# A change to a kernel

A Trainium2 kernel in Tile. Each change is traced through the code before it is run; then its result is given, and at the end why.

## The inputs

From the reference program:

~~~python
D_MODEL = 1024
BATCH = 1
SEQ = 1024
DEPTH = 1
HEAD_DIM = 64
SWA_HEADS = 8
SWA_KV_HEADS = 2
SWA_WINDOW = 128
DSA_HEADS = 8
DSA_KV_RANK = 128
IDX_HEADS = 8
IDX_DIM = 64
IDX_TOPK_MAX = 256
DSA_QBLOCK = 128
REL_BUCKETS = 32
REL_MAX_DIST = 128
N_SELF_HEADS = SWA_HEADS + DSA_HEADS
MEM_LEN = 256
MEM_HEADS = 4
MEM_HEAD_DIM = D_MODEL // MEM_HEADS
D_FF = 4 * D_MODEL
DN_ALPHA = (2.0 * DEPTH) ** 0.25
DN_BETA = (8.0 * DEPTH) ** -0.25
LN_EPS = 1e-5
NEG_INF = -1e30
IN_SPLITS = (SWA_HEADS * HEAD_DIM,
             SWA_KV_HEADS * HEAD_DIM,
             SWA_KV_HEADS * HEAD_DIM,
             DSA_HEADS * HEAD_DIM,
             DSA_KV_RANK,
             IDX_HEADS * IDX_DIM,
             IDX_DIM,
             IDX_HEADS)
D_IN = sum(IN_SPLITS)
MIX_WIDTH = (SWA_HEADS + DSA_HEADS) * HEAD_DIM
kernel_name = "hybrid_swa_sink_dsa_deepnorm_block"
~~~

The reference program's inputs, by name, type and shape:

~~~text
x: float32 [1, 1024, 1024]
mem: float32 [1, 256, 1024]
ln_emb_g: float32 [1024]
ln_emb_b: float32 [1024]
w_in: float32 [1, 1024, 1992]
b_in: float32 [1, 1992]
swa_sinks: float32 [1, 8]
dsa_kv_norm_g: float32 [1, 128]
dsa_w_uk: float32 [1, 8, 128, 64]
dsa_w_uv: float32 [1, 8, 128, 64]
idx_k_ln_g: float32 [1, 64]
idx_k_ln_b: float32 [1, 64]
rel_bias: float32 [32, 16]
w_o: float32 [1, 1024, 1024]
b_o: float32 [1, 1024]
ln1_g: float32 [1, 1024]
ln1_b: float32 [1, 1024]
xa_wq: float32 [1, 1024, 1024]
xa_bq: float32 [1, 1024]
xa_wkv: float32 [1, 1024, 2048]
xa_bkv: float32 [1, 2048]
xa_wo: float32 [1, 1024, 1024]
xa_bo: float32 [1, 1024]
ln2_g: float32 [1, 1024]
ln2_b: float32 [1, 1024]
w_up: float32 [1, 1024, 4096]
b_up: float32 [1, 4096]
w_down: float32 [1, 4096, 1024]
b_down: float32 [1, 1024]
ln3_g: float32 [1, 1024]
ln3_b: float32 [1, 1024]
~~~

## The kernel

This version passes the check below.

~~~python
import math
from contextlib import ExitStack
import concourse.bass as bass
import concourse.tile as tile
from concourse import mybir
from concourse._compat import with_exitstack
from concourse.masks import make_identity
F32 = mybir.dt.float32
F32R = mybir.dt.float32r
BF = mybir.dt.bfloat16
I32 = mybir.dt.int32
AF = mybir.ActivationFunctionType
OP = mybir.AluOpType
AX = mybir.AxisListType
T, D, M = 1024, 1024, 256
P = 128
KT = D // P
NB = T // P
H = 8
TOPK = 256
EPS = 1e-5
NEG = -1e30
ALPHA = 2.0 ** 0.25
BUCKETS = 32
@with_exitstack
def kernel_body(ctx: ExitStack, tc: tile.TileContext, x, mem, ln_emb_g, ln_emb_b, w_in, b_in,
                      swa_sinks, dsa_kv_norm_g, dsa_w_uk, dsa_w_uv, idx_k_ln_g, idx_k_ln_b, rel_bias,
                      w_o, b_o, ln1_g, ln1_b, xa_wq, xa_bq, xa_wkv, xa_bkv, xa_wo, xa_bo, ln2_g, ln2_b,
                      w_up, b_up, w_down, b_down, ln3_g, ln3_b, bucket_rows, out):
    nc = tc.nc
    PE, ACT, DVE, POOL, SP = nc.tensor, nc.scalar, nc.vector, nc.gpsimd, nc.sync
    x, mem, out = x[0], mem[0], out[0]
    w_in, w_o, xa_wq, xa_wkv, xa_wo, w_up, w_down = (w[0] for w in (w_in, w_o, xa_wq, xa_wkv, xa_wo, w_up, w_down))
    dsa_w_uk, dsa_w_uv = dsa_w_uk[0], dsa_w_uv[0]
    def pool(name, bufs=1, **kw):
        return ctx.enter_context(tc.tile_pool(name=name, bufs=bufs, **kw))
    def sub_pool(name, side=None):
        st = ExitStack()
        kw = {} if side is None else {"side": side}
        return st, st.enter_context(tc.tile_pool(name=name, bufs=1, reuse_waits="tile", **kw))
    pers = pool("pers")
    dram = pool("dram", space=bass.MemoryType.DRAM)
    def psum_pool(name):
        st = ExitStack()
        return st, st.enter_context(tc.tile_pool(name=name, bufs=1, space=bass.MemoryType.PSUM, reuse_waits="tile"))
    pst, psum = psum_pool("psa")
    def f(ap):
        return ap.bitcast(F32)
    def row_src(v, off, n, parts=P):
        return bass.AP(tensor=v.tensor, offset=v.offset + off, ap=[[0, parts], [1, n]])
    def rows(pl, v, off, n, tag="row", bufs=3):
        r = pl.tile([P, n], F32, name="row", tag=tag, bufs=bufs)
        SP.dma_start(r, row_src(v, off, n))
        return r
    def mm(o, a, b, start, stop):
        PE.matmul(o, a, b, start=start, stop=stop)
    def mm3(o, pairs, first=True, last=True):
        n = len(pairs)
        for i, (ah, al, bh, bl) in enumerate(pairs):
            mm(o, ah, bh, first and i == 0, False)
            mm(o, ah, bl, False, False)
            mm(o, al, bh, False, last and i == n - 1)
    ident = pers.tile([P, P], F32)
    make_identity(nc, ident)
    neg_half = pers.tile([P, 1], F32)
    DVE.memset(neg_half, -0.5)
    def rstd_of(pl, var, n=1, scale=1.0):
        r = pl.tile([P, n], F32, name="rstd", bufs=4)
        DVE.tensor_scalar(r, var, scale, EPS, op0=OP.mult, op1=OP.add)
        POOL.tensor_tensor(out=r, in0=r, in1=neg_half[:, 0:1].to_broadcast([P, n]), op=OP.pow)
        return r
    def norm_rows(pl, src, o, g, b, width):
        ch = (width + 511) // 512
        st = pl.tile([P, ch, 6], F32, name="bst", bufs=3)
        for c in range(ch):
            DVE.bn_stats(st[:, c], src[:, c * 512:min(width, c * 512 + 512)])
        mv = pl.tile([P, 2], F32, name="mv", bufs=3)
        DVE.bn_aggr(mv, st)
        r = rstd_of(pl, mv[:, 1:2])
        DVE.scalar_tensor_tensor(o, src, mv[:, 0:1], g, op0=OP.subtract, op1=OP.mult)
        DVE.scalar_tensor_tensor(o, o, r[:, 0:1], b, op0=OP.mult, op1=OP.add)
    pw = pool("pw", side="right")
    def wload(src, r0, nk, c0, nc_, pool_only=False):
        h = pw.tile([P, nk, nc_], F32R, name="wh", bufs=2)
        l = pw.tile([P, nk, nc_], F32R, name="wl", bufs=2)
        step = min(nk, 1024 // nc_)
        for k in range(0, nk, step):
            raw = pw.tile([P, step, nc_], F32, name="wr", bufs=2)
            r = r0 + k * P
            SP.dma_start(raw, src[r:r + step * P, c0:c0 + nc_].rearrange("(k p) c -> p k c", p=P))
            if pool_only:
                POOL.tensor_scalar(h[:, k:k + step], raw, 1.0, 1.0, op0=OP.mult, op1=OP.mult)
            else:
                ACT.activation(h[:, k:k + step], raw, AF.Copy)
            POOL.tensor_tensor(out=l[:, k:k + step], in0=raw, in1=f(h[:, k:k + step]), op=OP.subtract)
        return h, l
    NCOL = 77
    colst = pers.tile([P, NCOL], F32)
    sinkn = pers.tile([P, 8], F32)
    iwt = pers.tile([P, NB, 8], F32)
    ast, pa = sub_pool("pa")
    cT = pa.tile([P, 2, T], F32R)
    SCO = {}
    o0 = 0
    for n in range(2, NB):
        SCO[n] = o0
        o0 += (n + 1) * P
    xst, px = sub_pool("px")
    xT = px.tile([P, KT, 2, T], F32R)
    st0, p0 = sub_pool("p0")
    x0_d = dram.tile([NB, P, D], F32)
    kT_d = dram.tile([KT, P, M], F32)
    vwo_d = dram.tile([D, D], F32)
    va_d = dram.tile([NB, P, P], F32)
    ik_d = dram.tile([2, 64, T], F32)
    ka_d = dram.tile([2, 2, 64, T], F32)
    qa_d = dram.tile([H, 2, 64, T], F32)
    qb_d = dram.tile([H, 2, 64, T], F32)
    kb_d = dram.tile([H, 2, 64, T], F32)
    o_d = dram.tile([8, 2, P, T], F32)
    bias_d = dram.tile([2, 8, P, 384], F32)
    brow_d = dram.tile([2, 8, 384], F32)
    cr = p0.tile([NCOL, P], F32)
    for j0, v, off, n in ((0, b_in, 0, 5), (5, b_in, 768, 4), (9, b_in, 1408, 4), (13, xa_bq, 0, 8),
                          (21, xa_bkv, 0, 8), (29, b_up, 0, 32), (61, ln_emb_g, 0, 8), (69, ln_emb_b, 0, 8)):
        SP.dma_start(cr[j0:j0 + n], bass.AP(tensor=v.tensor, offset=v.offset + off, ap=[[P, n], [1, P]]))
    cv = p0.tile([8, P], F32)
    SP.dma_start(cv, bass.AP(tensor=xa_bkv.tensor, offset=xa_bkv.offset + D, ap=[[P, 8], [1, P]]))
    colv = pers.tile([P, 8], F32)
    def tables():
        pc = psum.tile([P, 512], F32, name="tr", bufs=3)
        PE.transpose(pc[:, :NCOL], cr, ident[:NCOL, :NCOL])
        PE.transpose(pc[:, 128:136], cv, ident[:8, :8])
        DVE.tensor_copy(colst, pc[:, :NCOL])
        DVE.tensor_copy(colv, pc[:, 128:136])
    C_QA, C_KA, C_QB, C_IQ, C_XQ, C_XK, C_UP, C_EG, C_EB = 0, 4, 5, 9, 13, 21, 29, 61, 69
    def bias_rows():
        tab = p0.tile([BUCKETS, 16], F32, name="tab")
        SP.dma_start(tab, rel_bias)
        oneh = p0.tile([BUCKETS, P + 1], F32, name="oneh")
        SP.dma_start(oneh, bucket_rows)
        SP.dma_start(sinkn, row_src(swa_sinks, 0, 8))
        DVE.tensor_scalar(sinkn, sinkn, -1.0, None, op0=OP.mult)
        for gidx in range(2):
            pb = psum.tile([P, 512], F32, name="mm", bufs=2)
            mm(pb[:8, :P + 1], tab[:, gidx * 8:gidx * 8 + 8], oneh, True, True)
            br = p0.tile([8, 384], F32, name="br", bufs=2)
            DVE.memset(br, NEG)
            if gidx == 0:
                DVE.tensor_copy(br[:, P:2 * P], pb[:8, :P])
            else:
                far = p0.tile([8, 1], F32, name="far")
                DVE.tensor_copy(far, pb[:8, P:P + 1])
                DVE.memset(br[:, 0:P], 0.0)
                DVE.tensor_scalar(br[:, P:2 * P], pb[:8, :P], far, None, op0=OP.subtract)
            SP.dma_start(brow_d[gidx], br)
            SP.dma_start(bias_d[gidx], bass.AP(tensor=brow_d.tensor, offset=brow_d[gidx].offset, ap=[[384, 8], [0, P], [1, 384]]))
    def bias_tile(pl, gidx, h, nh, bufs=2):
        bt = pl.tile([P, nh, 256], F32, name="bt%d" % gidx, bufs=bufs)
        s = bias_d[gidx, h]
        SP.dma_start(bt, bass.AP(tensor=s.tensor, offset=s.offset + 127, ap=[[383, P], [384 * P, nh], [1, 256]]))
        return bt
    xin = []
    def load_x(tb):
        xi = p0.tile([P, D], F32, name="xin", bufs=4)
        SP.dma_start(xi, x[tb * P:(tb + 1) * P])
        xin.append(xi)
    def norm_x(tb):
        st = p0.tile([P, 2, 6], F32, name="bst", bufs=3)
        for c in range(2):
            DVE.bn_stats(st[:, c], xin[tb][:, c * 512:c * 512 + 512])
        mv = p0.tile([P, 2], F32, name="mv", bufs=3)
        DVE.bn_aggr(mv, st)
        r = rstd_of(p0, mv[:, 1:2])
        nm = p0.tile([P, 1], F32, name="nm", bufs=3)
        DVE.tensor_scalar(nm, mv[:, 0:1], r[:, 0:1], -1.0, op0=OP.mult, op1=OP.mult)
        xn = p0.tile([P, D], F32, name="xn", bufs=6)
        ACT.activation(xn, xin[tb], AF.Identity, scale=r[:, 0:1], bias=nm[:, 0:1])
        SP.dma_start(x0_d[tb], xn)
        return xn
    for tb in range(6):
        load_x(tb)
    tables()
    TW = 328
    TC = ((0, 640, 128), (128, 1280, 128), (256, 1920, 72))
    traw = p0.tile([P, KT, TW], F32)
    btok = p0.tile([P, TW], F32)
    for d0, s0, n in TC:
        SP.dma_start(traw[:, :, d0:d0 + n], w_in[:, s0:s0 + n].rearrange("(k p) c -> p k c", p=P))
        SP.dma_start(btok[:, d0:d0 + n], row_src(b_in, s0, n))
    th = p0.tile([P, KT, TW], F32R)
    tl = p0.tile([P, KT, TW], F32R)
    for k in range(0, KT, 4):
        ACT.activation(th[:, k:k + 4], traw[:, k:k + 4], AF.Copy)
        POOL.tensor_tensor(out=tl[:, k:k + 4], in0=traw[:, k:k + 4], in1=f(th[:, k:k + 4]), op=OP.subtract)
    gk = rows(p0, dsa_kv_norm_g, 0, P, tag="row2")
    gi = rows(p0, idx_k_ln_g, 0, 64, tag="row2")
    bi = rows(p0, idx_k_ln_b, 0, 64, tag="row2")
    def tok_cols(tb):
        p = psum.tile([P, 512], F32, name="mm", bufs=2)
        mm3(p[:, :TW], [(xT[:, k, 0, tb * P:tb * P + P], xT[:, k, 1, tb * P:tb * P + P], th[:, k], tl[:, k])
                        for k in range(KT)])
        tk = p0.tile([P, TW], F32, name="tk", bufs=2)
        DVE.tensor_tensor(out=tk, in0=p[:, :TW], in1=btok, op=OP.add)
        SP.dma_start(va_d[tb], tk[:, 0:P])
        DVE.tensor_scalar(iwt[:, tb], tk[:, 320:328], 8.0 ** -0.5, None, op0=OP.mult)
        sq = p0.tile([P, P], F32, name="sq", bufs=2)
        ss = p0.tile([P, 1], F32, name="ss", bufs=2)
        ACT.activation(sq, tk[:, P:2 * P], AF.Square, accum_out=ss)
        r = rstd_of(p0, ss, 1, 1.0 / P)
        ci = p0.tile([P, P + 64], F32, name="ci", bufs=2)
        DVE.scalar_tensor_tensor(ci[:, 0:P], tk[:, P:2 * P], r[:, 0:1], gk, op0=OP.mult, op1=OP.mult)
        norm_rows(p0, tk[:, 256:320], ci[:, P:P + 64], gi, bi, 64)
        pt = psum.tile([P, 512], F32, name="lg", bufs=3)
        PE.transpose(pt[:, 0:P], ci[:, 0:P], ident)
        PE.transpose(pt[0:64, P:2 * P], ci[:, P:P + 64], ident)
        h = cT[:, 0, tb * P:tb * P + P]
        ACT.activation(h, pt[:, 0:P], AF.Copy)
        DVE.tensor_tensor(out=cT[:, 1, tb * P:tb * P + P], in0=pt[:, 0:P], in1=f(h), op=OP.subtract)
        ikt = p0.tile([64, 2, P], F32R, name="ikt", bufs=2)
        ACT.activation(ikt[:, 0], pt[0:64, P:2 * P], AF.Copy)
        DVE.tensor_tensor(out=ikt[:, 1], in0=pt[0:64, P:2 * P], in1=f(ikt[:, 0]), op=OP.subtract)
        SP.dma_start(ik_d[:, :, tb * P:tb * P + P].rearrange("l p t -> p l t"), f(ikt))
    def x_half(half, xns):
        for k in range(KT):
            p = psum.tile([P, 4, P], F32, name="tr", bufs=3)
            for i in range(4):
                PE.transpose(p[:, i], xns[i][:, k * P:(k + 1) * P], ident)
            t = p0.tile([P, 512], F32, name="xt", bufs=2)
            ACT.activation(t, p.rearrange("p i q -> p (i q)"), AF.Identity, scale=colst[:, C_EG + k:C_EG + k + 1],
                           bias=colst[:, C_EB + k:C_EB + k + 1])
            h = xT[:, k, 0, half * 512:half * 512 + 512]
            ACT.activation(h, t, AF.Copy)
            DVE.tensor_tensor(out=xT[:, k, 1, half * 512:half * 512 + 512], in0=t, in1=f(h), op=OP.subtract)
    for tb in (6, 7):
        load_x(tb)
    x_half(0, [norm_x(tb) for tb in range(4)])
    xns = [norm_x(tb) for tb in range(4, 8)]
    for tb in range(4):
        tok_cols(tb)
    x_half(1, xns)
    for tb in range(4, 8):
        tok_cols(tb)
    bias_rows()
    st0.close()
    HALVES = ((0, 512), (512, 512))
    pm = pool("pm", side="right", reuse_waits="tile")
    sst, psc = sub_pool("psc", "right")
    sc = psc.tile([P, o0], F32)
    fst, pf = sub_pool("pf")
    s1, p1 = sub_pool("p1", "right")
    def kdup(pl, src, tag, bufs):
        kk = pl.tile([P, 2, T], F32R, name="kk", tag=tag, bufs=bufs)
        for e in range(2):
            SP.dma_start(f(kk)[e * 64:e * 64 + 64], src.rearrange("l p t -> p l t"))
        return kk
    def load_q(pl, src, bufs):
        qs = pl.tile([P, T], F32R, name="qs", bufs=bufs)
        SP.dma_start(f(qs), src.rearrange("l p t -> (l p) t"))
        return qs
    def project(wh, wl, t0, n):
        p = psum.tile([P, 512], F32, name="mm", bufs=2)
        mm3(p[:, :n], [(wh[:, k], wl[:, k], xT[:, k, 0, t0:t0 + n], xT[:, k, 1, t0:t0 + n]) for k in range(KT)])
        return p[:, :n]
    def project_iq(w, j):
        cs = slice(j % 2 * P, j % 2 * P + P)
        bias = colst[:, C_IQ + j:C_IQ + j + 1]
        qs = [p1.tile([P, 768], F32R, name="qs", bufs=4) for _ in range(2)]
        for t0, n in ((256, 512), (768, 256)):
            p = project(w[0][:, :, cs], w[1][:, :, cs], t0, n)
            hl = pf.tile([P, 2, 512], F32R, name="hl", bufs=3)
            ACT.activation(hl[:, 0, :n], p, AF.Identity, bias=bias)
            DVE.scalar_tensor_tensor(hl[:, 1, :n], p, bias, f(hl[:, 0, :n]), op0=OP.add, op1=OP.subtract)
            for e in range(2):
                for r in range(2):
                    SP.dma_start(f(qs[e])[r * 64:r * 64 + 64, t0 - 256:t0 - 256 + n], f(hl)[e * 64:e * 64 + 64, r, :n])
        return qs
    def split_store(p, bias, scale, dst, t0, n):
        q = pf.tile([P, 512], F32, name="fo", bufs=2)
        ACT.activation(q[:, :n], p, AF.Identity, bias=bias, scale=scale)
        hl = pf.tile([P, 2, 512], F32R, name="hl", bufs=3)
        POOL.tensor_scalar(hl[:, 0, :n], q[:, :n], 1.0, 1.0, op0=OP.mult, op1=OP.mult)
        POOL.tensor_tensor(out=hl[:, 1, :n], in0=q[:, :n], in1=f(hl[:, 0, :n]), op=OP.subtract)
        for e in range(2):
            SP.dma_start(dst[e, :, :, t0:t0 + n].rearrange("l p t -> p l t"), f(hl)[e * 64:e * 64 + 64, :, :n])
    bka = pers.tile([P, 1], F32)
    DVE.tensor_scalar(bka, colst[:, C_KA:C_KA + 1], 0.125, None, op0=OP.mult)
    FW = {}
    def proj_unit(c0, nw, cs, bias, scale, dst, t0, n):
        if cs == 0 and t0 == 0:
            FW["p"] = wload(w_in, 0, KT, c0, nw, True)
        wh, wl = (x[:, :, cs:cs + P] for x in FW["p"])
        split_store(project(wh, wl, t0, n), bias, scale, dst, t0, n)
    fill = [(proj_unit, 512, P, 0, bka, 0.125, ka_d, t0, n) for t0, n in HALVES]
    for base, col, dst in ((0, C_QA, qa_d), (768, C_QB, qb_d)):
        for j in range(4):
            fill += [(proj_unit, base + j * P, 256, j % 2 * P, colst[:, col + j:col + j + 1], 1.0, dst[2 * j:2 * j + 2], t0, n)
                     for t0, n in HALVES]
    def latent_weights(pl, src, nm):
        raw = pf.tile([P, H, 64], F32, name="fo", bufs=2)
        SP.dma_start(raw, src.rearrange("h c d -> c h d"))
        h = pl.tile([P, H * 64], F32R, name=nm + "h")
        l = pl.tile([P, H * 64], F32R, name=nm + "l")
        ACT.activation(h, raw.rearrange("p h d -> p (h d)"), AF.Copy)
        POOL.tensor_tensor(out=l, in0=raw.rearrange("p h d -> p (h d)"), in1=f(h), op=OP.subtract)
        return h, l
    zcol = pers.tile([P, 1], F32)
    DVE.memset(zcol, 0.0)
    def lat(key, pl, src):
        FW[key] = latent_weights(pl, src, key)
    def latent_k(j, t0, n):
        ukh, ukl = FW["uk"]
        p = psum.tile([P, 512], F32, name="mm", bufs=2)
        mm3(p, [(ukh[:, j * P:j * P + P], ukl[:, j * P:j * P + P], cT[:, 0, t0:t0 + n], cT[:, 1, t0:t0 + n])])
        split_store(p, zcol, 0.125, kb_d[2 * j:2 * j + 2], t0, n)
    fill += [(lat, "uk", pf, dsa_w_uk), (lat, "uv", pa, dsa_w_uv)]
    fill += [(latent_k, j, t0, n) for j in range(4) for t0, n in HALVES]
    memT = [pm.tile([P, 4, 2, M], F32R, name="memT", tag="fb", bufs=2) for _ in range(2)]
    def mem_t(mt, g):
        mr = pf.tile([P, 512], F32, name="fo", bufs=2)
        SP.dma_start(mr, mem[mt * P:(mt + 1) * P, g * 512:g * 512 + 512])
        p = psum.tile([P, 4, P], F32, name="tr", bufs=3)
        for k in range(4):
            PE.transpose(p[:, k], mr[:, k * P:(k + 1) * P], ident)
        h = memT[g][:, :, 0, mt * P:mt * P + P]
        ACT.activation(h, p, AF.Copy)
        DVE.tensor_tensor(out=memT[g][:, :, 1, mt * P:mt * P + P], in0=p, in1=f(h), op=OP.subtract)
    def mem_proj(c):
        if c % 2 == 0:
            FW["w"] = wload(xa_wkv, 0, KT, c * P, 256)
        wh, wl = (x[:, :, c % 2 * P:c % 2 * P + P] for x in FW["w"])
        p = psum.tile([P, 512], F32, name="mm", bufs=2)
        mm3(p[:, :M], [(wh[:, k], wl[:, k], memT[k // 4][:, k % 4, 0], memT[k // 4][:, k % 4, 1]) for k in range(KT)])
        return p[:, :M]
    def mem_k(c):
        p = mem_proj(c)
        o = pf.tile([P, 512], F32, name="fo", bufs=2)
        ACT.activation(o[:, :M], p, AF.Identity, bias=colst[:, C_XK + c:C_XK + c + 1])
        SP.dma_start(kT_d[c], o[:, :M])
    def mem_v(h, d):
        if d == 0:
            FW["v"] = pf.tile([P, 2, 2, M], F32R, name="hl", bufs=3)
        vt = FW["v"]
        p = mem_proj(8 + 2 * h + d)
        bv = colv[:, 2 * h + d:2 * h + d + 1]
        ACT.activation(vt[:, d, 0], p, AF.Identity, bias=bv)
        DVE.scalar_tensor_tensor(vt[:, d, 1], p, bv, f(vt[:, d, 0]), op0=OP.add, op1=OP.subtract)
    def mem_vo(h, nh):
        vt = FW["v"]
        wh, wl = wload(xa_wo, h * 256, 2, nh * 512, 512)
        for mt in range(2):
            ms = slice(mt * P, mt * P + P)
            p = psum.tile([P, 512], F32, name="mm", bufs=2)
            mm3(p, [(vt[:, d, 0, ms], vt[:, d, 1, ms], wh[:, d], wl[:, d]) for d in range(2)])
            o = pf.tile([P, 512], F32, name="fo", bufs=2)
            ACT.activation(o, p, AF.Copy)
            SP.dma_start(vwo_d[h * 256 + mt * P:h * 256 + mt * P + P, nh * 512:nh * 512 + 512], o)
    fill += [(mem_t, mt, g) for mt in range(2) for g in range(2)] + [(mem_k, c) for c in range(KT)]
    for h in range(4):
        fill += [(mem_v, h, 0), (mem_v, h, 1), (mem_vo, h, 0), (mem_vo, h, 1)]
    fill.reverse()
    def fill_units(n):
        for _ in range(min(n, len(fill))):
            g, *a = fill.pop()
            g(*a)
    ik = kdup(p1, ik_d, "ik", 1)
    cm = p1.tile([P, P], F32, name="cm")
    DVE.memset(cm, 0.0)
    POOL.affine_select(out=cm, in_=cm, pattern=[[-1, P]], compare_op=OP.is_ge, fill=NEG, base=0, channel_multiplier=1)
    ring = [0]
    def index_scores(j, qs):
        for e in range(2):
            h = 2 * j + e
            for n in (2, 4, 6, 3, 5, 7):
                w = (n + 1) * P
                r = p1.tile([P, 1024], F32, name="r", bufs=3)
                for c0 in range(0, w, 512):
                    cw = min(512, w - c0)
                    ring[0] += 1
                    lg = psum.tile([P, 512], F32, name="lg", tag=("lg", "tr")[ring[0] % 2], bufs=3)
                    for hl in range(2):
                        mm(lg[:, :cw], qs[e][:, (n - 2) * P:(n - 1) * P], ik[:, hl, c0:c0 + cw], hl == 0, hl == 1)
                    ACT.activation(r[:, c0:c0 + cw], lg[:, :cw], AF.Relu, scale=0.125)
                s = sc[:, SCO[n]:SCO[n] + w]
                iw = iwt[:, n, h:h + 1]
                if h == 0:
                    DVE.tensor_scalar(s[:, :w - P], r[:, :w - P], iw, None, op0=OP.mult)
                    DVE.scalar_tensor_tensor(s[:, w - P:], r[:, w - P:w], iw, cm, op0=OP.mult, op1=OP.add)
                else:
                    DVE.scalar_tensor_tensor(s, r[:, :w], iw, s, op0=OP.mult, op1=OP.add)
    ahead = None
    for j in range(4):
        if j % 2 == 0:
            wq = wload(w_in, 0, KT, 1408 + j * P, 256)
        qs = project_iq(wq, j)
        if ahead is not None:
            index_scores(*ahead)
        ahead = (j, qs)
    index_scores(*ahead)
    SIGN = (NB - 2, NB - 1)
    thr = p1.tile([P, 6], I32)
    step = p1.tile([P, 6], I32)
    cnt0 = p1.tile([P, 6], F32)
    junk = {e: p1.tile([P, 1024], BF, name="junk" + e) for e in "va"}
    def srow(n):
        return sc[:, SCO[n]:SCO[n] + (n + 1) * P]
    def count(n, c, o):
        DVE.tensor_scalar(junk["v"][:, :(n + 1) * P], srow(n), f(c), None, op0=OP.is_ge, op1=OP.add, accum_out=o)
    class Chain:
        def __init__(self, blocks, sign):
            self.b, self.sign, k = blocks, sign, len(blocks)
            nm = str(blocks[0])
            self.t = p1.tile([P, k], I32, name="t" + nm)
            self.c = p1.tile([P, k], I32, name="c" + nm, bufs=2)
            self.u = p1.tile([P, k], I32, name="u" + nm, bufs=2)
            i0 = blocks[0] - 2
            if sign:
                DVE.tensor_scalar(self.t, thr[:, i0:i0 + k], -(1 << 31), None, op0=OP.bitwise_xor)
            else:
                DVE.tensor_copy(self.t, thr[:, i0:i0 + k])
            DVE.tensor_scalar(self.c, self.t, 1 << 30, None, op0=OP.bitwise_xor)
        def bit(self, b):
            k, nm = len(self.b), str(self.b[0])
            n = p1.tile([P, k], F32, name="n" + nm, bufs=2)
            for i, q in enumerate(self.b):
                if self.sign:
                    ACT.activation(junk["a"][:, :(q + 1) * P], srow(q), AF.Sign, bias=f(self.c[:, i:i + 1]),
                                   accum_out=n[:, i:i + 1])
                else:
                    count(q, self.c[:, i:i + 1], n[:, i:i + 1])
            least = 2 * TOPK - (self.b[0] + 1) * P if self.sign else TOPK
            u = p1.tile([P, k], I32, name="u" + nm, bufs=2)
            DVE.tensor_scalar(u, n, float(least), float(1 << b), op0=OP.is_ge, op1=OP.mult)
            if b:
                self.c = p1.tile([P, k], I32, name="c" + nm, bufs=2)
                DVE.scalar_tensor_tensor(self.c, self.t, 1 << (b - 1), u, op0=OP.bitwise_xor, op1=OP.bitwise_xor)
            DVE.tensor_tensor(out=self.t, in0=self.t, in1=u, op=OP.bitwise_xor)
    zero = p1.tile([P, 1], I32)
    DVE.memset(zero, 0)
    for n in range(2, NB):
        count(n, zero, cnt0[:, n - 2:n - 1])
    DVE.tensor_scalar(thr, cnt0, float(TOPK), -1.0, op0=OP.is_ge, op1=OP.add)
    DVE.tensor_scalar(step, thr, 2.0, 1.0, op0=OP.mult, op1=OP.add)
    chains = [Chain([n], True) for n in SIGN] + [Chain([n for n in range(2, NB) if n not in SIGN], False)]
    for b in range(30, -1, -1):
        for ch in chains:
            ch.bit(b)
        fill_units(2)
    for ch in chains:
        i0 = ch.b[0] - 2
        t2 = thr[:, i0:i0 + len(ch.b)]
        if not ch.sign:
            DVE.tensor_copy(t2, ch.t)
            continue
        lo, hi, c2 = (p1.tile([P, 1], I32, name=n + str(i0)) for n in ("lo", "hi", "cc"))
        DVE.tensor_scalar(t2, ch.t, -(1 << 31), None, op0=OP.bitwise_xor)
        DVE.tensor_scalar(lo, t2, 0xFFFF, None, op0=OP.bitwise_and)
        DVE.tensor_scalar(hi, t2, -0x10000, None, op0=OP.bitwise_and)
        DVE.tensor_tensor(out=lo, in0=lo, in1=step[:, i0:i0 + 1], op=OP.add)
        DVE.tensor_scalar(c2, lo, 0xFFFF, None, op0=OP.bitwise_and)
        DVE.tensor_tensor(out=lo, in0=lo, in1=c2, op=OP.subtract)
        DVE.tensor_tensor(out=hi, in0=hi, in1=lo, op=OP.add)
        DVE.tensor_tensor(out=c2, in0=c2, in1=hi, op=OP.bitwise_or)
        count(ch.b[0], c2, cnt0[:, i0:i0 + 1])
        DVE.tensor_scalar(lo, cnt0[:, i0:i0 + 1], float(TOPK), -1.0, op0=OP.is_ge, op1=OP.mult)
        DVE.tensor_tensor(out=c2, in0=c2, in1=t2, op=OP.bitwise_xor)
        DVE.tensor_tensor(out=c2, in0=c2, in1=lo, op=OP.bitwise_and)
        DVE.tensor_tensor(out=t2, in0=t2, in1=c2, op=OP.bitwise_xor)
    for n in range(2, NB):
        w = (n + 1) * P
        s = srow(n)
        t = f(thr[:, n - 2:n - 1])
        ngt = p1.tile([P, 2], F32, name="ngt", bufs=2)
        e = p1.tile([P, 1024], F32, name="r", bufs=3)
        pre = p1.tile([P, 1024], F32, name="r", bufs=3)
        DVE.tensor_scalar(junk["v"][:, :w], s, t, None, op0=OP.is_gt, op1=OP.add, accum_out=ngt[:, 0:1])
        DVE.tensor_scalar(ngt[:, 1:2], ngt[:, 0:1], -float(TOPK), None, op0=OP.add)
        DVE.tensor_scalar(e[:, :w], s, t, None, op0=OP.is_equal)
        DVE.tensor_tensor_scan(pre[:, :w], e[:, :w], e[:, :w], ngt[:, 1:2], OP.add, OP.bypass)
        DVE.scalar_tensor_tensor(e[:, :w], pre[:, :w], 0.0, e[:, :w], op0=OP.is_le, op1=OP.mult)
        DVE.scalar_tensor_tensor(e[:, :w], s, t, e[:, :w], op0=OP.is_gt, op1=OP.add)
        DVE.tensor_scalar(s, e[:, :w], -1.0, -NEG, op0=OP.add, op1=OP.mult)
    fill_units(len(fill))
    s1.close()
    fst.close()
    xst.close()
    srt, pq = sub_pool("pq", "right")
    s2, p2 = sub_pool("p2")
    mx = {}
    def mix_tile(half, k, pl, tag, bufs):
        t = pl.tile([P, 2, 2, 512], F32R, name="mx", tag=tag, bufs=bufs)
        raws = []
        for hl in range(2):
            raw = pw.tile([P, 2, 512], F32, name="wr", bufs=2)
            for e in range(2):
                SP.dma_start(raw[e * 64:e * 64 + 64], o_d[2 * k:2 * k + 2, e, hl * 64:hl * 64 + 64, half * 512:half * 512 + 512]
                             .rearrange("k p t -> p k t"))
            raws.append(raw)
        raw = raws[0]
        POOL.tensor_tensor(out=raw, in0=raw, in1=raws[1], op=OP.add)
        ACT.activation(t[:, :, 0], raw, AF.Copy)
        POOL.tensor_tensor(out=t[:, :, 1], in0=raw, in1=f(t[:, :, 0]), op=OP.subtract)
        mx[half, k] = t
    def split_probs(PT, pt):
        ACT.activation(PT[0], pt, AF.Copy)
        DVE.tensor_tensor(out=PT[1], in0=pt, in1=f(PT[0]), op=OP.subtract)
    VA = []
    for g in range(2):
        v = pm.tile([P, NB, P], F32R, name="VA", tag="fb", bufs=2)
        vraw = p2.tile([P, NB, 64], F32, name="VV", bufs=1)
        SP.dma_start(vraw, va_d[:, :, g * 64:g * 64 + 64].rearrange("n p d -> p n d"))
        ACT.activation(v[:, :, 0:64], vraw, AF.Copy)
        POOL.tensor_tensor(out=v[:, :, 64:P], in0=vraw, in1=f(v[:, :, 0:64]), op=OP.subtract)
        VA.append(v)
    def swa_unit(j, n2, KA, qs, bt):
        g = j // 2
        Lt = p2.tile([P, 2, 2, 260], F32, name="Lt", bufs=2)
        pe_ = p2.tile([P, 2, 2, 260], F32, name="pe_", bufs=4)
        sm = p2.tile([P, 3, 4], F32, name="sm", bufs=8)
        PT = p2.tile([P, 2, 2, 2, 2, P], F32R, name="PT", bufs=4)
        pv = psum.tile([P, 2, 2, P], F32, name="mm", bufs=2)
        for b in range(2):
            n = 2 * n2 + b
            lg = psum.tile([P, 2, 256], F32, name="lg", bufs=3)
            k0, s0 = (max(n - 1, 0) * P, 0 if n else P)
            w = 256 - s0
            for e in range(2):
                for hl in range(2):
                    mm(lg[:, e, s0:256], qs[e][:, n * P:n * P + P], KA[:, hl, k0:k0 + w], hl == 0, hl == 1)
            POOL.tensor_copy(Lt[:, b, :, 256], sinkn[:, 2 * j:2 * j + 2])
            for e in range(2):
                h = 2 * j + e
                i = 2 * b + e
                DVE.tensor_tensor_reduce(out=Lt[:, b, e, s0:256], in0=lg[:, e, s0:256], in1=bt[:, e, s0:], scale=-1.0,
                                         scalar=sinkn[:, h:h + 1], op0=OP.add, op1=OP.min, accum_out=sm[:, 0, i:i + 1])
                ACT.activation(pe_[:, b, e, s0:257], Lt[:, b, e, s0:257], AF.Exp, bias=sm[:, 0, i:i + 1], scale=-1.0,
                               accum_out=sm[:, 1, i:i + 1])
            DVE.reciprocal(sm[:, 2, 2 * b:2 * b + 2], sm[:, 1, 2 * b:2 * b + 2])
            for e in range(2):
                i = 2 * b + e
                POOL.tensor_scalar(pe_[:, b, e, s0:256], pe_[:, b, e, s0:256], sm[:, 2, i:i + 1], 1.0, op0=OP.mult, op1=OP.mult)
            sts = [1] if n == 0 else [0, 1]
            a = sts[0]
            pt = psum.tile([P, 2, 2, P], F32, name="tr", bufs=3)
            for s in sts:
                for e in range(2):
                    PE.transpose(pt[:, s, e], pe_[:, b, e, s * P:s * P + P], ident)
            split_probs((PT[:, 0, b, a:], PT[:, 1, b, a:]), pt[:, a:])
            for s in sts:
                for hl in range(2):
                    mm(pv[:, b], VA[g][:, n - 1 + s], PT[:, hl, b, s], s == a and hl == 0, s == 1 and hl == 1)
        o = p2.tile([P, 2, 256], F32, name="o", bufs=2)
        ACT.activation(o.rearrange("p e (b q) -> p b e q", b=2), pv, AF.Copy)
        SP.dma_start(o_d[j, :, :, n2 * 256:n2 * 256 + 256].rearrange("e p t -> p e t"), o)
    uvh, uvl = FW["uv"]
    def values(h0):
        vv = p2.tile([P, NB, 4, P], F32R, name="VV", bufs=1)
        us = slice(h0 * 64, h0 * 64 + 256)
        for s in range(0, NB, 2):
            p = psum.tile([P, 2, 256], F32, name="mm", bufs=2)
            for i in range(2):
                ts_ = slice((s + i) * P, (s + i) * P + P)
                mm3(p[:, i], [(cT[:, 0, ts_], cT[:, 1, ts_], uvh[:, us], uvl[:, us])])
            p_h = p.rearrange("p s (h d) -> p s h d", h=4)
            ACT.activation(vv[:, s:s + 2, :, 0:64], p_h, AF.Copy)
            DVE.tensor_tensor(out=vv[:, s:s + 2, :, 64:P], in0=p_h, in1=f(vv[:, s:s + 2, :, 0:64]), op=OP.subtract)
        return vv
    ident_r = p2.tile([P, P], F32R, name="ident_r")
    DVE.tensor_copy(ident_r, ident)
    none = p2.tile([P, 256], BF, name="none")
    DVE.memset(none, 0.0)
    def bias_parts(h):
        b = bias_tile(p2, 1, h, 1, 1)
        bb = p2.tile([P, 2, 256], F32R, name="bb", bufs=2)
        ACT.activation(bb[:, 0], b[:, 0], AF.Copy)
        POOL.tensor_tensor(out=bb[:, 1], in0=b[:, 0], in1=f(bb[:, 0]), op=OP.subtract)
        return bb
    def dsa_unit(h, n2, kk, qs, bb, VV):
        j, e = divmod(h, 2)
        ns = 2 * n2 + 2
        PT = [p2.tile([P, 2, 4, 2, P], F32R, name="PT", bufs=4) for _ in range((ns + 3) // 4)]
        for b in range(2):
            n = 2 * n2 + b
            w = (n + 1) * P
            wn = min(w, 256)
            Lt = p2.tile([P, 1040], F32, name="Lt", bufs=2)
            pe_ = p2.tile([P, 1040], F32, name="pe_", bufs=4)
            sm = p2.tile([P, 12], F32, name="sm", bufs=8)
            mask = srow(n) if n >= 2 else none[:, :w]
            for c0 in range(0, w, 512):
                cw = min(512, w - c0)
                ce = c0 + cw
                lg = psum.tile([P, 512], F32, name="lg", bufs=3)
                b0 = max(c0, w - wn)
                near = b0 < ce
                for hl in range(2):
                    mm(lg[:, :cw], qs[:, n * P:n * P + P], kk[:, hl, c0:ce], hl == 0, hl == 1 and not near)
                if near:
                    for hl in range(2):
                        mm(lg[:, b0 - c0:cw], ident_r, bb[:, hl, 256 - w + b0:256 - w + ce], False, hl == 1)
                DVE.tensor_tensor_reduce(out=Lt[:, c0:ce], in0=lg[:, :cw], in1=mask[:, c0:ce], scale=-1.0,
                                         scalar=sm[:, 0:1] if c0 else 3e38, op0=OP.add, op1=OP.min,
                                         accum_out=sm[:, 1:2] if ce == w else sm[:, 0:1])
            ACT.activation(pe_[:, :w], Lt[:, :w], AF.Exp, bias=sm[:, 1:2], scale=-1.0, accum_out=sm[:, 2:3])
            DVE.reciprocal(sm[:, 3:4], sm[:, 2:3])
            POOL.tensor_scalar(pe_[:, :w], pe_[:, :w], sm[:, 3:4], 1.0, op0=OP.mult, op1=OP.mult)
            for q in range((n + 4) // 4):
                m = min(4, n + 1 - 4 * q)
                pt = psum.tile([P, 4, P], F32, name="tr", bufs=3)
                for i in range(m):
                    PE.transpose(pt[:, i], pe_[:, (4 * q + i) * P:(4 * q + i + 1) * P], ident)
                split_probs((PT[q][:, 0, :m, b], PT[q][:, 1, :m, b]), pt[:, :m])
        pv = psum.tile([P, 2, P], F32, name="mm", bufs=2)
        for s in range(ns):
            for hl in range(2):
                q, i = divmod(s, 4)
                if s < ns - 1:
                    mm(pv, VV[:, s, h % 4], PT[q][:, hl, i], s == 0 and hl == 0, False)
                else:
                    mm(pv[:, 1], VV[:, s, h % 4], PT[q][:, hl, i, 1], False, hl == 1)
        o = p2.tile([P, 256], F32, name="od", bufs=2)
        DVE.tensor_copy(o, pv.rearrange("p b q -> p (b q)"))
        SP.dma_start(o_d[4 + j, e, :, n2 * 256:n2 * 256 + 256], o)
    for j in range(4):
        if j % 2 == 0:
            KA = kdup(pw, ka_d[j // 2], "wh", 2)
            VV = values(2 * j)
        qa = [load_q(pq, qa_d[2 * j + e], 8) for e in range(2)]
        bt = bias_tile(p2, 0, 2 * j, 2)
        dsa = []
        for h in (2 * j, 2 * j + 1):
            kk = kdup(pw, kb_d[h], "wl" if h % 2 else "wh", 2)
            dsa.append((h, kk, load_q(pq, qb_d[h], 8), bias_parts(h)))
        for n2 in range(NB // 2):
            swa_unit(j, n2, KA, qa, bt)
            for h, kk, qs, bb in dsa:
                dsa_unit(h, n2, kk, qs, bb, VV)
    w_ready = [wload(w_o, kc * 512, 4, 0, 512) for kc in range(2)]
    for k in range(2):
        mix_tile(0, k, pm, "fb", 2)
    s2.close()
    srt.close()
    sst.close()
    ast.close()
    pst.close()
    pst, psum = psum_pool("psd")
    pr = pool("pr", reuse_waits="tile")
    pact = pool("pact", reuse_waits="tile")
    s3, p3 = sub_pool("p3")
    xr = [pr.tile([P, D], F32, name=f"xr{i}") for i in range(NB)]
    def vec(v):
        return rows(pr, v, 0, D)
    NA = 10
    def act_tiles(n=4):
        return [pact.tile([P, 2, 2, 512], F32R, name="aT", bufs=NA) for _ in range(n)]
    def proj_tok(act, src, half, ready=(), between=None):
        ready = list(ready)
        for nh in range(2):
            ps = [psum.tile([P, 512], F32, name="mm", bufs=6) for _ in range(4)]
            for kc in range(2):
                wh, wl = ready.pop(0) if ready else wload(src, kc * 512, 4, nh * 512, 512)
                for i in range(4):
                    mm3(ps[i], [(act[kc * 2 + k // 2][:, k % 2, 0, i * P:i * P + P],
                                 act[kc * 2 + k // 2][:, k % 2, 1, i * P:i * P + P], wh[:, k], wl[:, k]) for k in range(4)],
                        kc == 0, kc == 1)
            for i in range(4):
                xs = xr[half * 4 + i][:, nh * 512:nh * 512 + 512]
                DVE.tensor_tensor(out=xs, in0=ps[i], in1=xs, op=OP.add)
            if nh == 0 and between is not None:
                between()
    def ln_half(half, g, b, dst):
        for i in range(4):
            tb = half * 4 + i
            t = pr.tile([P, D], F32, name="lt", bufs=2)
            norm_rows(pr, xr[tb], t, g, b, D)
            POOL.tensor_scalar(xr[tb], t, ALPHA, 1.0, op0=OP.mult, op1=OP.mult)
            for q in range(KT // 4):
                p = psum.tile([P, 2, 2, P], F32, name="tr", bufs=2)
                for k in range(4):
                    PE.transpose(p[:, k // 2, k % 2], t[:, (q * 4 + k) * P:(q * 4 + k + 1) * P], ident)
                for k in range(2):
                    h = dst[q * 2 + k][:, :, 0, i * P:i * P + P]
                    ACT.activation(h, p[:, k], AF.Copy)
                    DVE.tensor_tensor(out=dst[q * 2 + k][:, :, 1, i * P:i * P + P], in0=p[:, k], in1=f(h), op=OP.subtract)
    mix_tile(0, 2, pact, "aT", NA)
    mix_tile(0, 3, pact, "aT", NA)
    x1T = []
    for half in range(2):
        if half == 0:
            ag, ab, bo = vec(ln_emb_g), vec(ln_emb_b), rows(pr, b_o, 0, D, tag="lt", bufs=2)
            DVE.tensor_scalar(ag, ag, ALPHA, None, op0=OP.mult)
            DVE.scalar_tensor_tensor(ab, ab, ALPHA, bo, op0=OP.mult, op1=OP.add)
        for tb in range(half * 4, half * 4 + 4):
            SP.dma_start(xr[tb], x0_d[tb])
            DVE.tensor_tensor(out=xr[tb], in0=xr[tb], in1=ag, op=OP.mult)
            DVE.tensor_tensor(out=xr[tb], in0=xr[tb], in1=ab, op=OP.add)
        def next_mix():
            for k in range(4):
                mix_tile(1, k, pact, "aT", NA)
        proj_tok([mx[half, k] for k in range(4)], w_o, half, *((w_ready, next_mix) if half == 0 else ()))
        if half == 0:
            g1, b1 = vec(ln1_g), vec(ln1_b)
        x1T.append(act_tiles())
        ln_half(half, g1, b1, x1T[half])
    x2T = []
    for half in range(2):
        pT = [pm.tile([P, 2, 2, 512], F32R, name="pT", tag="fb", bufs=2) for _ in range(2)] + act_tiles(2)
        for h in range(4):
            wh, wl = wload(xa_wq, 0, KT, h * 256, 256)
            qT = p3.tile([P, 2, 2, 512], F32R, name="qT", bufs=1)
            for d in range(2):
                p = psum.tile([P, 512], F32, name="mm", bufs=6)
                mm3(p, [(wh[:, k, d * P:d * P + P], wl[:, k, d * P:d * P + P], x1T[half][k // 2][:, k % 2, 0],
                         x1T[half][k // 2][:, k % 2, 1]) for k in range(KT)])
                bq = colst[:, C_XQ + 2 * h + d:C_XQ + 2 * h + d + 1]
                ACT.activation(qT[:, d, 0], p, AF.Identity, bias=bq)
                DVE.scalar_tensor_tensor(qT[:, d, 1], p, bq, f(qT[:, d, 0]), op0=OP.add, op1=OP.subtract)
            raw = p3.tile([P, 2, 256], F32, name="kr", bufs=1)
            SP.dma_start(raw, kT_d[2 * h:2 * h + 2].rearrange("d p m -> p d m"))
            kh = p3.tile([P, 2, 256], F32R, name="kh")
            kl = p3.tile([P, 2, 256], F32R, name="kl")
            ACT.activation(kh, raw, AF.Copy)
            POOL.tensor_tensor(out=kl, in0=raw, in1=f(kh), op=OP.subtract)
            for t2 in range(2):
                sp = psum.tile([P, 2, 256], F32, name="mm", bufs=6)
                for i in range(2):
                    tk = slice((2 * t2 + i) * P, (2 * t2 + i + 1) * P)
                    mm3(sp[:, i], [(qT[:, d, 0, tk], qT[:, d, 1, tk], kh[:, d], kl[:, d]) for d in range(2)])
                sm = p3.tile([P, 3, 2], F32, name="sm3", bufs=3)
                DVE.tensor_reduce(out=sm[:, 0], in_=sp, op=OP.max, axis=AX.X)
                DVE.tensor_scalar(sm[:, 0], sm[:, 0], -0.0625, None, op0=OP.mult)
                pe_ = p3.tile([P, 2, 256], F32, name="pec", bufs=2)
                for i in range(2):
                    ACT.activation(pe_[:, i], sp[:, i], AF.Exp, bias=sm[:, 0, i:i + 1], scale=0.0625, accum_out=sm[:, 1, i:i + 1])
                DVE.reciprocal(sm[:, 2], sm[:, 1])
                for i in range(2):
                    POOL.tensor_scalar(pe_[:, i], pe_[:, i], sm[:, 2, i:i + 1], 1.0, op0=OP.mult, op1=OP.mult)
                pt = psum.tile([P, 2, 2, P], F32, name="tr", bufs=2)
                for m in range(2):
                    for i in range(2):
                        PE.transpose(pt[:, m, i], pe_[:, i, m * P:m * P + P], ident)
                ts_ = slice(t2 * 256, t2 * 256 + 256)
                hs = pT[h][:, :, 0, ts_]
                pt2 = pt.rearrange("p m i q -> p m (i q)")
                ACT.activation(hs, pt2, AF.Copy)
                DVE.tensor_tensor(out=pT[h][:, :, 1, ts_], in0=pt2, in1=f(hs), op=OP.subtract)
        if half == 0:
            bxo, g2, b2 = vec(xa_bo), vec(ln2_g), vec(ln2_b)
        for i in range(4):
            POOL.tensor_tensor(out=xr[half * 4 + i], in0=xr[half * 4 + i], in1=bxo, op=OP.add)
        proj_tok(pT, vwo_d, half)
        x2T.append(act_tiles())
        ln_half(half, g2, b2, x2T[half])
    s3.close()
    s4, p4 = sub_pool("p4")
    bdn = vec(b_down)
    for tb in range(NB):
        POOL.tensor_tensor(out=xr[tb], in0=xr[tb], in1=bdn, op=OP.add)
    g3, b3 = vec(ln3_g), vec(ln3_b)
    NFC = 8
    for c in range(NFC):
        ff = []
        for d in range(4):
            pl, tag, bufs = ((pact, "aT", NA), (pm, "fb", 2), (p4, "fc", 2))[(c * 4 + d) % 6 // 2]
            ff.append(pl.tile([P, 2, T], F32R, name="ff", tag=tag, bufs=bufs))
        ws = [wload(w_up, 0, KT, c * 512 + c2 * 256, 256) for c2 in range(2)]
        order = [(d, half) for half in range(2) for d in range(4)] if c == 0 else [(d, half) for d in range(4) for half in range(2)]
        for d, half in order:
            wh, wl = ws[d // 2]
            ds = slice(d % 2 * P, d % 2 * P + P)
            col = C_UP + c * 4 + d
            hs = slice(half * 512, half * 512 + 512)
            p = psum.tile([P, 512], F32, name="mm", bufs=6)
            mm3(p, [(wh[:, k, ds], wl[:, k, ds], x2T[half][k // 2][:, k % 2, 0], x2T[half][k // 2][:, k % 2, 1])
                    for k in range(KT)])
            r = pr.tile([P, 2, 512], F32, name="lt", bufs=2)
            ACT.activation(r[:, 0], p, AF.Relu, bias=colst[:, col:col + 1])
            DVE.tensor_tensor(out=r[:, 1], in0=r[:, 0], in1=r[:, 0], op=OP.mult)
            ACT.activation(ff[d][:, 0, hs], r[:, 1], AF.Copy)
            DVE.tensor_tensor(out=ff[d][:, 1, hs], in0=r[:, 1], in1=f(ff[d][:, 0, hs]), op=OP.subtract)
        dw = [wload(w_down, c * 512, 4, nh * 512, 512) for nh in range(2)]
        order = [(nh, tb) for nh in range(2) for tb in range(NB)] if c < NFC - 1 else \
            [(nh, tb) for tb in range(NB) for nh in range(2)]
        for nh, tb in order:
            wh, wl = dw[nh]
            p = psum.tile([P, 512], F32, name="mm", bufs=6)
            mm3(p, [(ff[k][:, 0, tb * P:tb * P + P], ff[k][:, 1, tb * P:tb * P + P], wh[:, k], wl[:, k]) for k in range(4)])
            xs = xr[tb][:, nh * 512:nh * 512 + 512]
            DVE.tensor_tensor(out=xs, in0=p, in1=xs, op=OP.add)
            if c == NFC - 1 and nh == 1:
                t = pr.tile([P, D], F32, name="lt", bufs=2)
                norm_rows(pr, xr[tb], t, g3, b3, D)
                SP.dma_start(out[tb * P:(tb + 1) * P], t)
    s4.close()
    pst.close()
_INS = ['x', 'mem', 'ln_emb_g', 'ln_emb_b', 'w_in', 'b_in', 'swa_sinks', 'dsa_kv_norm_g', 'dsa_w_uk', 'dsa_w_uv',
        'idx_k_ln_g', 'idx_k_ln_b', 'rel_bias', 'w_o', 'b_o', 'ln1_g', 'ln1_b', 'xa_wq', 'xa_bq', 'xa_wkv', 'xa_bkv',
        'xa_wo', 'xa_bo', 'ln2_g', 'ln2_b', 'w_up', 'b_up', 'w_down', 'b_down', 'ln3_g', 'ln3_b']
_OUTS = [((1, 1024, 1024), 'float32')]
def _bucket_rows():
    import numpy as np
    n = np.concatenate([np.arange(P)[::-1], [P]])
    nf = np.maximum(n, 1).astype(np.float32)
    ex = BUCKETS // 2
    big = ex + (np.log(nf / np.float32(ex)) / np.float32(math.log(128 / ex)) * (BUCKETS - ex)).astype(np.int32)
    b = np.where(n < ex, n, np.minimum(big, BUCKETS - 1))
    return (np.arange(BUCKETS)[:, None] == b[None]).astype(np.float32)
def _build(nc, arrays, inputs, **kw):
    import numpy as _np
    args = []
    named = [(n, inputs[n]) for n in _INS] + [("bucket_rows", _bucket_rows())]
    for name, v in named:
        a = _np.ascontiguousarray(v)
        arrays[f"in_{name}_dram"] = a
        args.append(nc.dram_tensor(f"in_{name}_dram", a.shape, mybir.dt.from_np(a.dtype), kind="ExternalInput").ap())
    for i, (shape, dtype) in enumerate(_OUTS):
        args.append(nc.dram_tensor(f"out_{i}_dram", shape, mybir.dt.from_np(_np.dtype(dtype)), kind="ExternalOutput").ap())
    with tile.TileContext(nc, schedule_with_timeline_sim=True) as tc:
        kernel_body(tc, *args, **kw)
def kernel(**inputs):
    import concourse.bacc as _bacc
    from concourse.bass_utils import run_bass_kernel_spmd as _run
    nc = _bacc.Bacc("TRN2", target_bir_lowering=False, num_devices=1)
    arrays = {}
    _build(nc, arrays, inputs)
    r = _run(nc, [arrays], core_ids=[0])
    return r.results[0]["out_0_dram"]
~~~

## The check

Each version is built for the chip and then run in the instruction-level simulator with its race detector on. The run must end, and the outputs must be finite and agree with the reference within bounds. A version can fail by a data race, a semaphore race, a deadlock, NaN or inf, wrong values, a read of memory that it has not written, or a refusal by the build. The simulator fills memory that was never written with NaN and refuses most reads of bytes that still belong to an earlier tile. Tile gives a tile its slot at its first write; tiles of one tag take their slots in the order in which the code first writes them, while other ready work may be reordered; a deadlock over slots is found when the kernel is built.

## Change 1, to the kernel above

~~~diff
--- before.py
+++ after.py
@@ -487,20 +487,21 @@
     srt, pq = sub_pool("pq", "right")
     s2, p2 = sub_pool("p2")
     mx = {}
-    def mix_tile(half, k, pl, tag, bufs):
+    def mix_tile(half, k, pl, tag, bufs, rpl, rtag, rbufs, eng):
         t = pl.tile([P, 2, 2, 512], F32R, name="mx", tag=tag, bufs=bufs)
-        raws = []
+        raw = rpl.tile([P, 2, 2, 512], F32, name="mxr", tag=rtag, bufs=rbufs)
         for hl in range(2):
-            raw = pw.tile([P, 2, 512], F32, name="wr", bufs=2)
             for e in range(2):
-                SP.dma_start(raw[e * 64:e * 64 + 64], o_d[2 * k:2 * k + 2, e, hl * 64:hl * 64 + 64, half * 512:half * 512 + 512]
-                             .rearrange("k p t -> p k t"))
-            raws.append(raw)
-        raw = raws[0]
-        POOL.tensor_tensor(out=raw, in0=raw, in1=raws[1], op=OP.add)
-        ACT.activation(t[:, :, 0], raw, AF.Copy)
-        POOL.tensor_tensor(out=t[:, :, 1], in0=raw, in1=f(t[:, :, 0]), op=OP.subtract)
+                SP.dma_start(raw[e * 64:e * 64 + 64, hl],
+                             o_d[2 * k:2 * k + 2, e, hl * 64:hl * 64 + 64, half * 512:half * 512 + 512].rearrange("k p t -> p k t"))
+        eng.tensor_tensor(out=raw[:, 0], in0=raw[:, 0], in1=raw[:, 1], op=OP.add)
+        ACT.activation(t[:, :, 0], raw[:, 0], AF.Copy)
+        eng.tensor_tensor(out=t[:, :, 1], in0=raw[:, 0], in1=f(t[:, :, 0]), op=OP.subtract)
         mx[half, k] = t
+    neg_one = p2.tile([P, 1], F32, name="neg_one")
+    DVE.memset(neg_one, -1.0)
+    def recip(o, v, n):
+        POOL.tensor_tensor(out=o, in0=v, in1=neg_one[:, 0:1].to_broadcast([P, n]), op=OP.pow)
     def split_probs(PT, pt):
         ACT.activation(PT[0], pt, AF.Copy)
         DVE.tensor_tensor(out=PT[1], in0=pt, in1=f(PT[0]), op=OP.subtract)
@@ -535,7 +536,7 @@
                                          scalar=sinkn[:, h:h + 1], op0=OP.add, op1=OP.min, accum_out=sm[:, 0, i:i + 1])
                 ACT.activation(pe_[:, b, e, s0:257], Lt[:, b, e, s0:257], AF.Exp, bias=sm[:, 0, i:i + 1], scale=-1.0,
                                accum_out=sm[:, 1, i:i + 1])
-            DVE.reciprocal(sm[:, 2, 2 * b:2 * b + 2], sm[:, 1, 2 * b:2 * b + 2])
+            recip(sm[:, 2, 2 * b:2 * b + 2], sm[:, 1, 2 * b:2 * b + 2], 2)
             for e in range(2):
                 i = 2 * b + e
                 POOL.tensor_scalar(pe_[:, b, e, s0:256], pe_[:, b, e, s0:256], sm[:, 2, i:i + 1], 1.0, op0=OP.mult, op1=OP.mult)
@@ -602,7 +603,7 @@
                                          scalar=sm[:, 0:1] if c0 else 3e38, op0=OP.add, op1=OP.min,
                                          accum_out=sm[:, 1:2] if ce == w else sm[:, 0:1])
             ACT.activation(pe_[:, :w], Lt[:, :w], AF.Exp, bias=sm[:, 1:2], scale=-1.0, accum_out=sm[:, 2:3])
-            DVE.reciprocal(sm[:, 3:4], sm[:, 2:3])
+            recip(sm[:, 3:4], sm[:, 2:3], 1)
             POOL.tensor_scalar(pe_[:, :w], pe_[:, :w], sm[:, 3:4], 1.0, op0=OP.mult, op1=OP.mult)
             for q in range((n + 4) // 4):
                 m = min(4, n + 1 - 4 * q)
@@ -637,7 +638,7 @@
                 dsa_unit(h, n2, kk, qs, bb, VV)
     w_ready = [wload(w_o, kc * 512, 4, 0, 512) for kc in range(2)]
     for k in range(2):
-        mix_tile(0, k, pm, "fb", 2)
+        mix_tile(0, k, pm, "fb", 2, pw, "wl", 2, POOL)
     s2.close()
     srt.close()
     sst.close()
@@ -682,8 +683,8 @@
                     h = dst[q * 2 + k][:, :, 0, i * P:i * P + P]
                     ACT.activation(h, p[:, k], AF.Copy)
                     DVE.tensor_tensor(out=dst[q * 2 + k][:, :, 1, i * P:i * P + P], in0=p[:, k], in1=f(h), op=OP.subtract)
-    mix_tile(0, 2, pact, "aT", NA)
-    mix_tile(0, 3, pact, "aT", NA)
+    for k in (2, 3):
+        mix_tile(0, k, pact, "aT", NA, p3, "qT", 1, DVE)
     x1T = []
     for half in range(2):
         if half == 0:
@@ -696,7 +697,7 @@
             DVE.tensor_tensor(out=xr[tb], in0=xr[tb], in1=ab, op=OP.add)
         def next_mix():
             for k in range(4):
-                mix_tile(1, k, pact, "aT", NA)
+                mix_tile(1, k, pact, "aT", NA, p3, "qT", 1, DVE)
         proj_tok([mx[half, k] for k in range(4)], w_o, half, *((w_ready, next_mix) if half == 0 else ()))
         if half == 0:
             g1, b1 = vec(ln1_g), vec(ln1_b)
~~~

### Trace

1. Hunks in order.
 - `mix_tile` gains `rpl, rtag, rbufs, eng`. Its two `wr` staging tiles become one `raw` of `[P, 2, 2, 512]` F32, whose planes are indexed by `hl`.
 - `neg_one` `[P, 1]` is added in `p2`, with `recip` on GpSimd using `OP.pow`.
 - `swa_unit` calls `recip` on `sm[:, 2, 2b:2b+2]` with n = 2.
 - `dsa_unit` calls `recip` on `sm[:, 3:4]` with n = 1.
 - The two early `mix_tile` calls stage in `pw`, tag `wl`, 2 bufs, on POOL.
 - `mix_tile(0, 2)` and `(0, 3)` stage in `p3`, tag `qT`, 1 buf, on DVE.
 - `next_mix` stages its four the same way.

2. Contents of the new `raw`. For each `hl` in 0, 1 and `e` in 0, 1, a DMA fills `raw[e * 64:e * 64 + 64, hl]`, shape 64 x 2 x 512. The source slice, rearranged to `p k t`, is also 64 x 2 x 512. The four DMAs therefore cover partitions 0-127 and both planes completely. The add reads `raw[:, 0]` and `raw[:, 1]`, the Copy reads `raw[:, 0]`, and the subtract reads `raw[:, 0]` with `f(t[:, :, 0])`. All these bytes have a writer, and the sum is the same as the old one. The values are sound if the tile gets a slot.

3. Is `recip` legal and numerically right? Its inputs are `sm` and `neg_one`, both SBUF, so the Trainium skill's PSUM page, which bars GpSimd from PSUM, is not breached. `DVE.memset(neg_one, -1.0)` precedes both unit functions in code, and Tile tracks the read after the write. The form matches `rstd_of`, which already runs `POOL.tensor_tensor` with `to_broadcast` and `OP.pow`. In `swa_unit` the output is `[P, 2]` and the broadcast `[P, 2]`; in `dsa_unit` both are `[P, 1]`. The row sum contains the largest exponential, near 1, so it is positive and x to the power -1 is finite. The following `POOL.tensor_scalar` reads the result as a pointer scalar; each partition's scalar lies in the same partition that the same Q7 core wrote, and Tile adds its own waits. Nothing fails here.

4. Is `neg_one` alive at every use? It lives in `p2`, closed by `s2.close()`. `recip` is called only in the two units, both issued before that close. Its growth is one column, so no space sum is called for.

5. Slots of tag `wl` in `pw`. The tag has two slots: `l = pw.tile([P, nk, nc_], F32R, name="wl", bufs=2)`. In the attention phase the users are `kdup(pw, kb_d[h], "wl" if h % 2 else "wh", 2)`, so h = 1, 3, 5, 7 take the slots in turn. A tile of `[P, 8, 256]`, `[P, 4, 512]` or `[P, 2, 1024]` is 8192 bytes per partition, and the new `raw` is 2 x 2 x 512 x 4 = 8192 as well. The size fits; the question is when a slot frees.

6. The code after the attention loop reads:
 `w_ready = [wload(w_o, kc * 512, 4, 0, 512) for kc in range(2)]`
 then `mix_tile(0, k, pm, "fb", 2, pw, "wl", 2, POOL)` for k = 0, 1.
 In first-write order on tag `wl`: kk for h = 5, kk for h = 7, then l of `w_ready[0]`, l of `w_ready[1]`, then raw of mix(0, 0), raw of mix(0, 1). When the attention matmuls finish with the kk tiles, l0 takes the slot of h = 5 and l1 the slot of h = 7. Both slots are then held by `w_ready`.

7. When does raw of mix(0, 0) get its slot? It needs l0 released, and a tile is released after all its accessors. The accessors of l0 are its POOL subtract in `wload` and the matmuls reached through `wh, wl = ready.pop(0) if ready else wload(...)` in `proj_tok` for half 0, nh = 0, kc = 0. The third matmul term there is `mm(o, ah, bl, False, False)`, with `bl` being `wl[:, k]`, so l0 is not free until those matmuls are done.

8. Can those matmuls run before mix(0, 0)? For kc = 0 the operand is `act[kc * 2 + k // 2]`, that is `mx[0, 0]` for k = 0, 1 and `mx[0, 1]` for k = 2, 3. `mx[0, 0]` is `t`, written by `ACT.activation(t[:, :, 0], raw[:, 0], AF.Copy)` and by the POOL subtract, both of which read `raw`. So raw(0, 0) waits for l0's release, l0 waits for the kc = 0 matmuls, the matmuls wait for `mx[0, 0]`, and `mx[0, 0]` waits for raw(0, 0). That is a closed cycle.

9. Could the other slot break it? l1 is popped at kc = 1, where the matmuls read `mx[0, 2]` and `mx[0, 3]`, staged in `p3`. Those matmuls come after the kc = 0 group on the same `ps` banks: `mm3(..., kc == 0, kc == 1)` starts each group at kc = 0 and continues it at kc = 1, so the accumulation into `ps[i]` orders them behind. l1 is therefore held too. Could reordering let the raws go first? Tiles of one tag are first written in code order, and `wload` precedes `mix_tile`, so l0 and l1 always come first. Both escapes fail.

10. Did the old code have this cycle? There the staging tag was `wr`, whose tiles in the two `w_ready` loads are released once `h` and `l` are formed, with no dependence on `proj_tok`. The slot wait on `wl` is new.

11. The `p3` staging, briefly. `qT` has one slot of 8192 bytes, and raw of mix(0, 2) is finished by its own add, Copy and subtract before mix(0, 3) needs it. `next_mix` repeats this four times, and the cross-attention `qT` comes later in code. `aT` holds 2 + 4 + 4 = 10 tiles against `NA = 10`. There is no cycle of its own here.

12. Weighing: contents, shapes, the GpSimd power and the `p3` staging hold up. The slot cycle on `wl` depends on no timing: two slots, two weight tiles that only the projection frees, and a projection that needs the staging tile queued behind them. It is expected to be found while the kernel is built, as a deadlock, before any value is computed.

Verdict before the run: it deadlocks (chance of passing: 3 in 100).

### Result

The version deadlocked.

~~~text
DeadlockException: Deadlock detected!
Tile mxr_7042 (needed by I-7043, InstDMACopy from kernel.py::495) is waiting for a slot of tag 'wl' of pool 'pw' (bufs=2); all of that tag's slots are held by wl_7022, wl_7032.
Tile kr_8225 (needed by I-8226, InstDMACopy from kernel.py::720) is waiting for a slot of tag 'kr' (without tag= or offset=, a tile's tag is its name) of pool 'p3' (bufs=1); all of that tag's slots are held by kr_8096.
Tile wh_7266 (needed by I-7270, InstActivation from kernel.py::94) is waiting for a slot of tag 'wh' (without tag= or offset=, a tile's tag is its name) of pool 'pw' (bufs=2); all of that tag's slots are held by wh_7021, wh_7031.
Tile kh_8098 (needed by I-8100, InstActivation from kernel.py::723) is waiting for a slot of tag 'kh' (without tag= or offset=, a tile's tag is its name) of pool 'p3' (bufs=1); all of that tag's slots are held by kh_7969.
Tile wr_7326 (needed by I-7327, InstDMACopy from kernel.py::90) is waiting for a slot of tag 'wr' (without tag= or offset=, a tile's tag is its name) of pool 'pw' (bufs=2); all of that tag's slots are held by wr_7268, wr_7272.
Tile row_8420 (needed by I-8421, InstDMACopy from kernel.py::53) is waiting for a slot of tag 'row' (without tag= or offset=, a tile's tag is its name) of pool 'pr' (bufs=3); all of that tag's slots are held by row_7386, row_7388, row_8418.
If the tiles on a line above must be live at the same time, raise bufs= for their tag or give some of them another tag.
  line 826, in kernel: _build(nc, arrays, inputs)
  line 819, in _build: with tile.TileContext(nc, schedule_with_timeline_sim=True) as tc:
~~~

## Trying a fix

Steps 6 to 8 found this fault: `mxr_7042` is raw of mix(0, 0), and `wl_7022` and `wl_7032` are l0 and l1 of `w_ready`. The two staging tiles must be first written before those weights, so the two calls move ahead.

~~~diff
--- before.py
+++ after.py
@@ -637,7 +637,7 @@
             for h, kk, qs, bb in dsa:
                 dsa_unit(h, n2, kk, qs, bb, VV)
-    w_ready = [wload(w_o, kc * 512, 4, 0, 512) for kc in range(2)]
     for k in range(2):
         mix_tile(0, k, pm, "fb", 2, pw, "wl", 2, POOL)
+    w_ready = [wload(w_o, kc * 512, 4, 0, 512) for kc in range(2)]
     s2.close()
     srt.close()
~~~

Each raw now comes behind the kk tiles, h = 5 and 7, in first-write order, and is released by its own add, Copy and subtract. These need only `o_d` and an `fb` slot, which `VA` gives back after attention. Then l0 and l1 follow, and the projection finds its operands. Slot sizes and counts stay the same. The remaining risk is a fault in the `p3` staging that the deadlock hid; step 11 speaks against it. Chance of passing: 90 in 100.

The patched version passed the check.

The run confirms that the reordered writes build and agree with the reference; it was not run on a chip. The patch cures the fault and keeps the whole change. It gives up an overlap: l0 can no longer take the slot of h = 5 before mix(0, 0) has staged. The cause's "must be first written before those weights" is too strong: staging in tag `PT` of `p2`, also 8192 bytes, would likely serve, untried.

## Why change 1 failed

The deciding rule comes from the stated check: tiles of one tag are first written in code order, so a staging tile whose call stands behind two weight loads cannot overtake them on a tag with two slots. Before the change the staging used tag `wr`. Its tiles ahead of the two early staging calls are released once the high and low parts are formed, which there needs nothing from `proj_tok`, so those staging tiles did not wait for the projection.

On a chip. The build stops while the instructions are being ordered, so no program exists and nothing reaches a chip.

The trace in hindsight. Steps 6 to 8 decided it, and their cycle holds. Step 7 has one slip: `mm(o, ah, bl, False, False)` is the second matmul of each triple in `mm3`, and the third is the one with `al` and `bh`. The matmul that reads l0 is still in the kc = 0 group, so nothing in the cycle changes. Step 9 rightly closes the escape through the second slot. Recounted: `raw` is 2 x 2 x 512 x 4 = 8192 bytes, and `aT` takes 2 + 4 + 4 = 10 of `NA = 10`. The patched version keeps `recip`, `neg_one` and the `p3` staging, so the doubts of steps 2, 3, 4 and 11 are settled for the simulator. The trace named no second fault, and the run showed none.

To carry over. When a staging tile is moved to another tag, list the tiles first written before it on that tag and ask whether what releases them needs the data being staged.
